# A change to a kernel

A Trainium2 kernel in Tile for eight cores. Each change is traced through the code before it is run; then its result is given, and at the end why.

## The inputs

From the reference program:

~~~python
D_MODEL = 1024
BATCH = 1
SEQ = 256
DEPTH = 4
N_MIXERS = 3
N_A_LAYERS = (DEPTH + 2) // 3
N_B_LAYERS = (DEPTH + 1) // 3
N_C_LAYERS = DEPTH // 3
N_MOD = 9
D_FF = 2816
HEAD_DIM = 64
BLOCK = 128
NORM_EPS = 1e-6
DA_HEADS = D_MODEL // (2 * HEAD_DIM)
DA_V_DIM = 2 * HEAD_DIM
SUBLN_EPS = 1e-5
RW_HEADS = D_MODEL // HEAD_DIM
RW_DECAY_LORA = 64
RW_ICLR_LORA = 64
RW_GATE_LORA = 160
RW_LNX_EPS = 64e-5
SW_Q_HEADS = D_MODEL // HEAD_DIM
SW_KV_HEADS = 2
SW_GROUP = SW_Q_HEADS // SW_KV_HEADS
SW_WINDOW = 128
SW_Q_DIM = SW_Q_HEADS * HEAD_DIM
SW_KV_DIM = SW_KV_HEADS * HEAD_DIM
kernel_name = "hybrid_diffattn_rwkv7_swasink_macaron"
_first_inputs = setup_float32
~~~

The reference program's inputs, by name, type and shape, before any split over the cores:

~~~text
x: bfloat16 [1, 256, 1024]
c: bfloat16 [1, 1024]
norm_g: bfloat16 [4, 3, 1024]
ada_w: bfloat16 [4, 1024, 9216]
ada_b: bfloat16 [4, 9216]
ffn_w_in: bfloat16 [4, 2, 1024, 5632]
ffn_w_out: bfloat16 [4, 2, 2816, 1024]
da_w_qkv: bfloat16 [2, 1024, 3072]
da_w_o: bfloat16 [2, 1024, 1024]
da_q_norm_g: bfloat16 [2, 64]
da_k_norm_g: bfloat16 [2, 64]
da_lambda: bfloat16 [2, 4, 64]
da_subln_g: bfloat16 [2, 128]
rw_mu: bfloat16 [1, 6, 1024]
rw_w_rkv: bfloat16 [1, 3, 1024, 1024]
rw_w_o: bfloat16 [1, 1024, 1024]
rw_decay_w0: bfloat16 [1, 1024]
rw_decay_w1: bfloat16 [1, 1024, 64]
rw_decay_w2: bfloat16 [1, 64, 1024]
rw_iclr_a0: bfloat16 [1, 1024]
rw_iclr_a1: bfloat16 [1, 1024, 64]
rw_iclr_a2: bfloat16 [1, 64, 1024]
rw_gate_g1: bfloat16 [1, 1024, 160]
rw_gate_g2: bfloat16 [1, 160, 1024]
rw_k_k: bfloat16 [1, 1024]
rw_k_a: bfloat16 [1, 1024]
rw_r_k: bfloat16 [1, 16, 64]
rw_lnx_g: bfloat16 [1, 1024]
rw_lnx_b: bfloat16 [1, 1024]
sw_w_qkv: bfloat16 [1, 1024, 1280]
sw_w_o: bfloat16 [1, 1024, 1024]
sw_q_norm_g: bfloat16 [1, 64]
sw_k_norm_g: bfloat16 [1, 64]
sw_sinks: bfloat16 [1, 16]
~~~

## The kernel

This version passes the check below. Parts that the changes do not touch are left out, as marked.

~~~python
import math
import numpy as np
import concourse.bass as bass
import concourse.tile as tile
from concourse import mybir
F32 = mybir.dt.float32
BF = mybir.dt.bfloat16
FH = mybir.dt.float16
AF = mybir.ActivationFunctionType
OP = mybir.AluOpType
AX = mybir.AxisListType
GROUPS = [list(range(8))]
T = 128
ALL = ("core_a", "core_b", "hbm")
KSC = float(2.0 ** 16)
def input_shard_spec():
    return {
        "x": (None, None, ALL),
        "norm_g": (None, None, ALL),
        "ada_w": (None, None, ALL),
        "ada_b": (None, ALL),
        "ffn_w_out": (None, None, ALL, None),
# ... lines 23 to 38 left out
def _const_table():
# ... lines 40 to 42 left out
    def add(name, a):
        nonlocal off
        full = np.zeros((128, a.shape[1]), np.float32)
        full[: a.shape[0]] = a
        cols[name] = (off, a.shape[1])
        parts.append(full)
        off += a.shape[1]
# ... lines 50 to 59 left out
    incl = (j[:, None] <= j[None, :]).astype(np.float32)
    add("amask", np.block([[strict, incl], [strict, incl]]))
    t, s = j[:, None], j[None, :]
    lv = []
# ... lines 64 to 67 left out
    add("lvT", np.concatenate([m.T for m in lv], axis=1))
    return np.concatenate(parts, axis=1).astype(np.float32), cols
def kernel(tc: tile.TileContext, ins: dict, outs: list) -> None:
    nc = tc.nc
    from contextlib import ExitStack
    es = ExitStack()
    V, S, P, PE = nc.vector, nc.scalar, nc.gpsimd, nc.tensor
    cp = es.enter_context(tc.sbuf_pool(name="cp", bufs=1))
    wp = es.enter_context(tc.sbuf_pool(name="wp", bufs=3))
    sb = es.enter_context(tc.sbuf_pool(name="sb", bufs=1))
    pp = es.enter_context(tc.psum_pool(name="pp", bufs=3))
    cnt = [0]
    COMMON = {f"{n}{h}" for n in ("tg", "tu", "fb", "hl", "x2", "ssm", "ssr", "rs", "hn", "msg", "rec", "x", "fe", "hm", "pm", "pr", "y", "xb", "outm") for h in range(2)} | {"modm", "modr"}
    def psum(h=2):
        cnt[0] += 1
        return pp.tile([128, 512], F32, name=f"ps{cnt[0]}", tag=f"ps{h}", bufs=2 if h == 2 else 3)
    cur_pool = [sb]
    def st(shape, dt, tag, bufs=None):
        cnt[0] += 1
        kw = {} if bufs is None else {"bufs": bufs}
        return (sb if tag in COMMON else cur_pool[0]).tile(shape, dt, name=f"{tag}_{cnt[0]}", tag=tag, **kw)
    pid = nc.sync.partition_id()
    vpid = nc.vector.partition_id()
    S.preload_act_table_set("natural_log_exp_and_others")
    hist = []
    SYNC = mybir.DependencyInfo(mybir.DependencyClass.Sync, mybir.DependencyReason.DATA)
    def wload(out, in_, depth=2):
        d = nc.sync.dma_start(out=out, in_=in_)
        if len(hist) >= depth:
            tc.add_manual_dep(d.ins, hist[-depth].ins.name, SYNC, reason="bounded prefetch")
        hist.append(d)
    table, cols = _const_table()
    ctab = nc.inline_tensor(table, name="ctab")
    ct = cp.tile([128, table.shape[1]], F32, name="ct")
    def C(name):
        o, n = cols[name]
        return ct[:, o : o + n]
    R = {}
    tiles = {}
    class Rows:
        def __init__(self, nm, n):
            self.t = cp.tile([n, 128], BF, name=f"rows{nm}")
            self.p = cp.tile([128, n], F32, name=f"prm{nm}")
            self.n, self.nm, self.used = n, nm, 0
        def add(self, eng, name, src, n, dup=False):
            R[name] = (self, self.used)
            for hh in range(2) if dup else (0,):
                dst = self.t[self.used : self.used + n, hh * 64 : hh * 64 + 64] if dup else self.t[self.used : self.used + n, :]
                eng.dma_start(out=dst, in_=src)
            self.used += n
        def finish(self):
            assert self.used == self.n
            ps = pp.tile([128, 128], BF, name=f"pst_{self.nm}", tag="ps2", bufs=2)
            PE.transpose(ps[:, 0 : self.n], self.t[:], identb[0 : self.n, 0 : self.n])
            V.tensor_copy(self.p[:], ps[:, 0 : self.n])
    def PR(name, k=0, n=1):
        r, o = R[name]
        return r.p[:, o + k : o + k + n]
    ra = Rows("a", 56)
    ra.add(nc.sync, "c", ins["c"][0].rearrange("(k p) -> k p", p=128), 8)
    nc.scalar.dma_start(out=ct[:, 0:256], in_=ctab[:, 0:256])
    adaw = {}
    def load_ada(i, depth=2):
        adaw[i] = wp.tile([128, 8, 1152], BF, name=f"adaw{i}", tag="ada", bufs=1)
        src = ins["ada_w"][i].rearrange("(k p) f -> p k f", p=128)
        for k in range(8):
            wload(adaw[i][:, k, :], src[:, k, :], depth)
# ... lines 135 to 137 left out
    xrow = cp.tile([128, 2, 128], BF, name="xrow")
# ... lines 139 to 150 left out
    lamt = cp.tile([128, 2, 4, 64], BF, name="lamt")
# ... lines 152 to 155 left out
    sinkb = cp.tile([128, 2], BF, name="sinkb")
    nc.gpsimd.dma_start(out=sinkb[:], in_=ins["sw_sinks"][0].partition_broadcast(128))
    identb = cp.tile([128, 128], BF, name="identb")
    V.tensor_copy(identb[:], C("ident"))
    kc = cp.tile([128, 8], F32, name="kc")
# ... lines 161 to 163 left out
    def sigmoid(out, in_, bias=None):
        r = slice(0, in_.shape[0])
        S.activation(out, in_, AF.Relu, bias=C40[r] if bias is None else bias)
        S.activation(out, out, AF.Exp, scale=-1.0, bias=C40[r])
        S.activation(out, out, AF.Ln, bias=ONE[r])
        S.activation(out, out, AF.Exp, scale=-1.0)
    ra.finish()
    ce = cp.tile([128, 8], F32, name="ce")
    sigmoid(ce[:], PR("c", 0, 8))
    V.tensor_mul(ce[:], ce[:], PR("c", 0, 8))
    cond = cp.tile([128, 8, 2], BF, name="cond")
    V.tensor_copy(cond[:, :, 0], ce[:])
    V.tensor_sub(cond[:, :, 1], ce[:], cond[:, :, 0])
    coming = {}
    def exchange(out_ap, in_ap, stream, **pat):
        with tc.collective(replica_groups=GROUPS, shared_outs=[out_ap], sems=1, stream=stream) as cc:
            (r,) = cc.sems
            inc = cc.remote_dma_broadcast_einops(out_ap, in_ap, remote_sem=r, **pat)
        assert stream not in coming
        coming[stream] = lambda: cc.wait_inc(r, inc, acquire=[out_ap])
    def arrive(stream):
        coming.pop(stream)()
    def allgather(out_ap, in_ap, pat, stream):
        exchange(out_ap, in_ap, stream, repeat=pat)
    def alltoall(out_ap, in_ap, stream):
        exchange(out_ap, in_ap, stream, rearrange="R p S f -> S p R f")
    MOD = {}
    def do_mod(i):
        ps = psum()
        for b in range(9):
            yield "p", 0.45
            for k in range(8):
                PE.matmul(ps[:, 2 * b : 2 * b + 2], adaw[i][:, k, b * 128 : (b + 1) * 128], cond[:, k, :], start=k == 0, stop=k == 7)
        yield "w", 2.6
        msg = st([128, 9], F32, "modm")
        V.tensor_reduce(msg[:], ps[:, 0:18].rearrange("p (b s) -> p b s", s=2), AX.X, OP.add)
        V.tensor_add(msg[:], msg[:], PR("ada_b", 9 * i, 9))
        rec = st([128, 8, 9], F32, "modr")
        allgather(rec[:], msg[:], "R p b -> S p R b", "C")
        yield "w", 0.6
        arrive("C")
        own = cp.tile([128, 9, 1], F32, name=f"mod{i}")
        view = rec[:].rearrange("p r b -> p (r b)").rearrange("p (j c) -> p j c", c=8)
        V.tensor_copy(own[:], view[:, :, bass.ds(vpid, 1)])
        m = {}
        gsx = cp.tile([128, 6], F32, name=f"gs{i}")
        shb = cp.tile([128, 3, 2, 1], BF, name=f"shb{i}")
        for n in range(3):
            V.tensor_scalar(gsx[:, n : n + 1], own[:, 3 * n + 1, :], 1.0, PR("norm_g", 3 * i + n), OP.add, OP.mult)
            V.tensor_copy(shb[:, n, 0, :], own[:, 3 * n, :])
            V.tensor_tensor(shb[:, n, 1, :], own[:, 3 * n, :], shb[:, n, 0, :], OP.subtract)
            m[n] = (gsx[:, n : n + 1], own[:, 3 * n, :], shb[:, n])
            V.tensor_scalar(gsx[:, 3 + n : 4 + n], own[:, 3 * n + 2, :], 1.0 if n == 1 else 0.5, None, OP.mult)
        m["g"] = [gsx[:, 3 + n : 4 + n] for n in range(3)]
        MOD[i] = m
    W = {}
    ffnbuf = []
    for n in range(2):
        ffnbuf.append((wp.tile([128, 8, 704], BF, name=f"win{n}", bufs=1), wp.tile([128, 3, 1024], BF, name=f"wout{n}", bufs=1)))
        P.memset(ffnbuf[n][1][0:32, 2, :], 0.0)
    def load_ffn(i, j, depth=2):
        win, wo = ffnbuf[(2 * i + j) % 2]
        src = ins["ffn_w_in"][i, j].rearrange("(k p) f -> p k f", p=128)
        for g in range(2):
            for k in range(0, 8, 2):
                wload(win[:, k : k + 2, g * 352 : (g + 1) * 352], src[:, k : k + 2, bass.ds(pid * 352 + g * 2816, 352)], depth)
        for kb in range(2):
            wload(wo[:, kb, :], ins["ffn_w_out"][i, j][kb * 128 : (kb + 1) * 128, :], depth)
        wload(wo[32:128, 2, :], ins["ffn_w_out"][i, j][256:352, :], depth)
        W["ffn", i, j] = (win, wo)
    def kp(ap):
        return ap.rearrange("(k p) f -> p k f", p=128)
    def load_da(j):
        wq = wp.tile([128, 8, 3, 128], BF, name=f"wqkv{j}", tag="wqkv", bufs=1)
        src = kp(ins["da_w_qkv"][j])
        for g in range(3):
            wload(wq[:, :, g, :], src[:, :, bass.ds(pid * 128 + g * 1024, 128)])
        wo = wp.tile([128, 8, 128], BF, name=f"dawo{j}", tag="mixwo", bufs=2)
        wload(wo[:], kp(ins["da_w_o"][j]))
        W["da", j] = (wq, wo)
    def load_rw(w1, wt):
        wr = wt.tile([128, 3, 8, 128], BF, name="wrkv")
        for n in range(3):
            wload(wr[:, n], kp(ins["rw_w_rkv"][0, n]))
        wl = wt.tile([128, 8, 288], BF, name="wlora")
# ... lines 249 to 251 left out
        w2 = w1.tile([128, 4, 128], BF, name="wl2")
# ... lines 253 to 256 left out
        wo = wp.tile([128, 8, 128], BF, name="rwwo", tag="mixwo", bufs=2)
        wload(wo[:], kp(ins["rw_w_o"][0]))
        W['rwprep'] = lambda: rw_prep(w1, wt, wr, wl, w2, wo)
    def rw_prep(w1, wt, wr, wl, w2, wo):
        cur = w1.tile([128, 3, 8, 128], FH, name="wcur")
        prv = w1.tile([128, 3, 8, 128], FH, name="wprv")
        mu = PR("mu", 0, 48).rearrange("p (n k) -> p n k", k=8)
        def mub(n, w):
            return mu[:, n, :].unsqueeze(2).broadcast_to([128, 8, w])
        tmp = wt.tile([128, 8, 160], F32, name="wtmp")
        tmp2 = wt.tile([128, 8, 160], F32, name="wtmp2")
# ... lines 268 to 272 left out
        lcur = w1.tile([128, 8, 288], FH, name="lcur")
        lprv = w1.tile([128, 8, 288], FH, name="lprv")
        lol = w1.tile([128, 2, 8, 64], FH, name="lol")
# ... lines 276 to 285 left out
    def load_sw():
        wq = wp.tile([128, 8, 3, 128], BF, name="wqkvs", tag="wqkv", bufs=1)
        src = kp(ins["sw_w_qkv"][0])
        wload(wq[:, :, 0, :], src[:, :, bass.ds(pid * 128, 128)])
        kv = nc.sync.snap(pid // 4)
        for g in range(2):
            for d in range(2):
                wload(wq[:, :, 1 + g, d * 64 : d * 64 + 64], src[:, :, bass.ds(kv * 64 + (1024 + 128 * g), 64)])
        wo = wp.tile([128, 8, 128], BF, name="swwo", tag="mixwo", bufs=2)
        wload(wo[:], kp(ins["sw_w_o"][0]))
        W["sw"] = (wq, wo)
    def rsqrt(out, in_, scale, eps):
        S.activation(out, in_, AF.Ln, scale=scale, bias=eps)
        S.activation(out, out, AF.Exp, scale=-0.5)
    def split2(dst_hi, dst_lo, src):
        S.copy(dst_hi, src)
        V.tensor_tensor(dst_lo, src, dst_hi, OP.subtract)
    HN = ["A", "B"]
    mixpool = lambda nm: tc.sbuf_pool(name=nm, bufs=1, reuse_waits="tile")
    def ss_exchange(h, x2):
        yield "p", 0.3
        ps = psum(h)
        PE.matmul(ps[0:1, 0:T], C("ones")[:, 0:1], x2[:], start=True, stop=True)
        yield "w", 2.4
        sm = st([1, T], F32, f"ssm{h}")
        V.tensor_copy(sm[:], ps[0:1, 0:T])
        sr = st([8, T], F32, f"ssr{h}")
        allgather(sr[:], sm[:], "R p f -> S (R p) f", "s" + HN[h])
        yield "p", 0.3
        arrive("s" + HN[h])
        ps2 = psum(h)
        PE.matmul(ps2[:, 0:T], C("ones")[0:8, :], sr[:], start=True, stop=True)
        rs = st([128, T], F32, f"rs{h}")
        rsqrt(rs[:], ps2[:, 0:T], 1.0 / 1024, EPS6)
        return rs
    def post_norm_exchange(h, x, mod, dt, split):
        gs, sh, shb = mod
        ns = 2 if split else 1
        msg = st([128, ns, T + 1], dt, f"msg{h}")
        V.tensor_scalar(msg[:, 0, 0:T], x, gs, None, OP.mult)
        x2 = st([128, T], F32, f"x2{h}")
        S.activation(x2[:], x, AF.Square)
        if split:
            V.scalar_tensor_tensor(msg[:, 1, 0:T], x, gs, msg[:, 0, 0:T], OP.mult, OP.subtract)
            V.tensor_copy(msg[:, :, T : T + 1], shb)
        else:
            V.tensor_copy(msg[:, 0, T : T + 1], sh)
        rec = st([128, 8, ns, T + 1], dt, f"rec{h}")
        allgather(rec[:].rearrange("p r s f -> p r (s f)"), msg[:].rearrange("p s f -> p (s f)"), "R p f -> S p R f", HN[h])
        yield "w", 0.4
        rs = yield from ss_exchange(h, x2)
        arrive(HN[h])
        return rec, rs
    def norm_exchange(h, x, mod, dt, prevcol):
        gs, sh, _ = mod
        x2 = st([128, T], F32, f"x2{h}")
        S.activation(x2[:], x, AF.Square)
        yield "w", 0.4
        rs = yield from ss_exchange(h, x2)
        yield "w", 4.0
        hn = st([128, T], F32, f"hn{h}")
        V.tensor_tensor(hn[:], x, rs[:], OP.mult)
        msg = st([128, 2, T + 1], dt, f"msg{h}")
        V.tensor_scalar(hn[:], hn[:], gs, sh, OP.mult, OP.add)
        split2(msg[:, 0, 1:], msg[:, 1, 1:], hn[:])
        if prevcol is None:
            V.memset(msg[:, :, 0:1], 0.0)
        else:
            V.tensor_copy(msg[:, :, 0:1], prevcol)
        rec = st([128, 8, 2, T + 1], dt, f"rec{h}")
        allgather(rec[:].rearrange("p r s f -> p r (s f)"), msg[:].rearrange("p s f -> p (s f)"), "R p f -> S p R f", HN[h])
        return msg, rec
    def out_proj(h, o_f32, wo, x, g):
        msg = st([128, 2, T], BF, f"msg{h}")
        split2(msg[:, 0, :], msg[:, 1, :], o_f32)
        rec = st([128, 8, 2, T], BF, f"rec{h}")
        allgather(rec[:].rearrange("p r s f -> p r (s f)"), msg[:].rearrange("p s f -> p (s f)"), "R p f -> S p R f", HN[h])
        yield "w", 2.6
        yield "p", 1.1
        arrive(HN[h])
        ps = psum(h)
        for k in range(8):
            for s in range(2):
                PE.matmul(ps[:, 0:T], wo[:, k, :], rec[:, k, s, :], start=k == 0 and s == 0, stop=k == 7 and s == 1)
        xn = st([128, T], F32, f"x{h}", bufs=3)
        V.scalar_tensor_tensor(xn[:], ps[:, 0:T], g, x, OP.mult, OP.add)
        yield "w", 0.3
        return xn[:]
    def scaled(h, ps, rs, n, dst):
        V.tensor_tensor(dst, ps[:, 0 : n * (T + 1)].rearrange("p (n f) -> p n f", n=n)[:, :, 0:T], rs[:].unsqueeze(1).broadcast_to([128, n, T]), OP.mult)
    def shcol(ps, n):
        return ps[:, 0 : n * (T + 1)].rearrange("p (n f) -> p n f", n=n)[:, :, T]
    def ffn(h, i, j, x, split):
        mod = MOD[i][2 * j]
        g = MOD[i]["g"][2 * j]
        win, wo = W["ffn", i, j]
        ns = 2 if split else 1
        rec, rs = yield from post_norm_exchange(h, x, mod, BF, split)
        pg, pu = psum(h), psum(h)
        T1 = T + 1
        fb = st([128, 9], F32, f"fb{h}")
        e = st([128, 3, T], F32, f"fe{h}")
        for (pt, base) in ((pg, 0), (pu, 352)):
            for m, c0 in enumerate((0, 128, 224)):
                yield "p", 0.6 * ns
                for k in range(8):
                    for s in range(ns):
                        PE.matmul(pt[:, m * T1 : (m + 1) * T1], win[:, k, base + c0 : base + c0 + 128], rec[:, k, s, :], start=k == 0 and s == 0, stop=k == 7 and s == ns - 1)
            if base == 0:
                tg = st([128, 3, T], F32, f"tg{h}")
                scaled(h, pg, rs, 3, tg[:])
                V.tensor_copy(fb[:, 0:3], shcol(pg, 3))
                V.tensor_scalar(fb[:, 3:6], shcol(pg, 3), 40.0, None, OP.add)
                for m in range(3):
                    sigmoid(e[:, m], tg[:, m], fb[:, 3 + m : 4 + m])
        tu = st([128, 3, T], F32, f"tu{h}")
        scaled(h, pu, rs, 3, tu[:])
        V.tensor_copy(fb[:, 6:9], shcol(pu, 3))
        hm = st([128, ns, 384], BF, f"hm{h}")
        for m in range(3):
            V.scalar_tensor_tensor(e[:, m], tg[:, m], fb[:, m : m + 1], e[:, m], OP.add, OP.mult)
            if split:
                V.scalar_tensor_tensor(e[:, m], tu[:, m], fb[:, 6 + m : 7 + m], e[:, m], OP.add, OP.mult)
                split2(hm[:, 0, m * T : (m + 1) * T], hm[:, 1, m * T : (m + 1) * T], e[:, m])
            else:
                V.scalar_tensor_tensor(hm[:, 0, m * T : (m + 1) * T], tu[:, m], fb[:, 6 + m : 7 + m], e[:, m], OP.add, OP.mult)
        yield "w", 1.4 if split else 1.0
        dt = F32 if split else BF
        msg = st([128, 8, T], dt, f"pm{h}", bufs=1)
        for q in range(2):
            py = psum(h)
            for m in range(4):
                yield "p", 0.25 * ns
                for kb in range(3):
                    for s in range(ns):
                        PE.matmul(py[:, m * T : (m + 1) * T], wo[:, kb, (4 * q + m) * 128 : (4 * q + m + 1) * 128], hm[:, s, kb * T : (kb + 1) * T], start=kb == 0 and s == 0, stop=kb == 2 and s == ns - 1)
            dst = msg[:, 4 * q : 4 * q + 4, :].rearrange("p a f -> p (a f)")
            (S.copy if q == 0 else V.tensor_copy)(dst, py[:, :])
        done("ffn", i, j)
        rc = st([128, 8, T], dt, f"pr{h}", bufs=1)
        alltoall(rc[:], msg[:], HN[h])
        yield "w", 3.4 if split else 2.4
        xn = st([128, T], F32, f"x{h}", bufs=3)
        if split:
            arrive(HN[h])
            y = st([128, T], F32, f"y{h}")
            V.tensor_reduce(y[:], rc[:].rearrange("p r f -> p f r"), AX.X, OP.add)
            V.scalar_tensor_tensor(xn[:], y[:], g, x, OP.mult, OP.add)
            yield "w", 1.5
        else:
            yield "p", 0.6
            arrive(HN[h])
            ps = psum(h)
            for r in range(8):
                PE.matmul(ps[:, 0:T], identb[:], rc[:, r, :], start=r == 0, stop=r == 7)
            V.scalar_tensor_tensor(xn[:], ps[:, 0:T], g, x, OP.mult, OP.add)
            yield "w", 0.3
        return xn[:]
    def qknorm(h, t3, gq, gk):
        qk = t3[:, 0:2, :].rearrange("p n f -> p (n f)")
        sq = st([128, 2 * T], F32, f"sq{h}")
        S.activation(sq[:], qk, AF.Square)
        yield "w", 0.5
        yield "p", 0.5
        pm = psum(h)
        PE.matmul(pm[:, 0 : 2 * T], C("bones"), sq[:], start=True, stop=True)
        rs = st([128, 2 * T], F32, f"qrs{h}")
        rsqrt(rs[:], pm[:, 0 : 2 * T], 1.0, EPS6)
        yield "w", 1.2
        qz = st([128, 2, T], F32, f"qz{h}")
        V.memset(qz[64:128, 0, :], 0.0)
        V.memset(qz[0:64, 1, :], 0.0)
        for c in range(2):
            a = slice(64 * c, 64 * c + 64)
            V.scalar_tensor_tensor(qz[a, c, :], t3[a, 0, :], gq[a], rs[a, 0:T], OP.mult, OP.mult)
        kn = st([128, T], F32, f"kn{h}")
        V.scalar_tensor_tensor(kn[:], t3[:, 1, :], gk, rs[:, T : 2 * T], OP.mult, OP.mult)
        yield "w", 0.5
        return qz, kn
    def pe_t(h, dst, src, eng):
        ps = psum(h)
        PE.transpose(ps[:, 0:128], src, C("ident"))
        if eng is S:
            S.copy(dst, ps[:, 0:128])
        else:
            eng.tensor_copy(dst, ps[:, 0:128])
    LAM = {}
    def do_lam(j, li):
        pr = cp.tile([128, 2, 64], F32, name=f"lp{j}")
        for a in range(2):
            V.tensor_tensor(pr[:, a, :], lamt[:, j, 2 * a, :], lamt[:, j, 2 * a + 1, :], OP.mult)
        s2 = cp.tile([128, 2], F32, name=f"ls{j}")
        V.tensor_reduce(s2[:], pr[:], AX.X, OP.add)
        S.activation(s2[:], s2[:], AF.Exp)
        nl = cp.tile([128, 2], F32, name=f"nl{j}")
        V.tensor_tensor(nl[:, 0:1], s2[:, 1:2], s2[:, 0:1], OP.subtract)
        V.tensor_scalar(nl[:, 0:1], nl[:, 0:1], -li, None, OP.add)
        V.tensor_scalar(nl[:, 1:2], PR("subln", j), 1.0 - li, None, OP.mult)
        LAM[j] = nl
    KV = {}
    def qkv(h, i, x, wq, dt, split):
        ns = 2 if split else 1
        rec, rs = yield from post_norm_exchange(h, x, MOD[i][1], dt, split)
        pq = psum(h)
        T1 = T + 1
        for g in range(3):
            yield "p", 0.6 * ns
            for k in range(8):
                for s in range(ns):
                    PE.matmul(pq[:, g * T1 : (g + 1) * T1], wq[:, k, g, :], rec[:, k, s, :], start=k == 0 and s == 0, stop=k == 7 and s == ns - 1)
        t3 = st([128, 3, T], F32, f"t3{h}")
        scaled(h, pq, rs, 3, t3[:])
        tb = st([128, 3], F32, f"tb{h}")
        V.tensor_copy(tb[:], shcol(pq, 3))
        V.tensor_tensor(t3[:], t3[:], tb[:].unsqueeze(2).broadcast_to([128, 3, T]), OP.add)
        yield "w", 1.2
        return t3
    def da(h, i, x, split):
        j = i // 3
        wq, wo = W["da", j]
        t3 = yield from qkv(h, i, x, wq, BF, split)
        qz, kn = yield from qknorm(h, t3, PR("daq", j), PR("dak", j))
        yield "p", 0.3
        vt = st([128, 128], F32, f"vt{h}")
        pe_t(h, vt[:], t3[:, 2, :], S)
        KV["da", j, h] = (kn, vt)
        yield "g", lambda: ("da", j, 0) in KV
        blocks = [KV["da", j, hh] for hh in range(h + 1)]
        nk = 128 * len(blocks)
# ... lines 515 to 525 left out
        sm = st([128, 8], F32, f"smx{h}")
# ... lines 527 to 544 left out
        po = psum(h)
# ... lines 546 to 551 left out
        pm = psum(h)
        PE.matmul(pm[:, 0:T], C("ones"), sq[:], start=True, stop=True)
        rs = st([128, T], F32, f"ors{h}")
        rsqrt(rs[:], pm[:, 0:T], 1.0 / 128, EPS5)
        yield "w", 0.8
        o = st([128, T], F32, f"of{h}")
        V.scalar_tensor_tensor(o[:], po[:, 0:T], LAM[j][:, 1:2], rs[:], OP.mult, OP.mult)
        xn = yield from out_proj(h, o[:], wo, x, MOD[i]["g"][1])
        return xn
    def swa(h, i, x):
        wq, wo = W["sw"]
# ... lines 563 to 565 left out
        ps = psum(h)
# ... lines 567 to 571 left out
        KV["sw", h] = (kn, vz)
        yield "g", lambda: ("sw", 0) in KV
        blocks = [KV["sw", hh] for hh in range(h + 1)]
        nk = 128 * len(blocks)
# ... lines 576 to 582 left out
        for c in range(2):
            if h:
                V.tensor_tensor(sc[:, c, 0:128], pv[:, c, 0:128], C("pmask"), OP.add)
            V.tensor_tensor(sc[:, c, nk - 128 : nk], pv[:, c, nk - 128 : nk], C("cmask"), OP.add)
        sm = st([128, 12], F32, f"swm{h}")
        V.tensor_reduce(sm[:, 0:2], sc[:], AX.X, OP.max)
        V.scalar_tensor_tensor(sm[:, 0:2], sm[:, 0:2], 0.125, sinkb[:], OP.mult, OP.max)
        V.tensor_scalar(sm[:, 2:4], sm[:, 0:2], -1.0, None, OP.mult)
        yield "w", 1.8
        for c in range(2):
            S.activation(sc[:, c, :], sc[:, c, :], AF.Exp, scale=0.125, bias=sm[:, 2 + c : 3 + c], accum_out=sm[:, 4 + c : 5 + c])
        V.tensor_tensor(sm[:, 6:8], sinkb[:], sm[:, 0:2], OP.subtract)
        S.activation(sm[:, 6:8], sm[:, 6:8], AF.Exp)
        yield "w", 1.0
        V.tensor_tensor(sm[:, 6:8], sm[:, 6:8], sm[:, 4:6], OP.add)
        V.reciprocal(sm[:, 8:10], sm[:, 6:8])
        aT = st([128, 2, len(blocks), 128], F32, f"saT{h}")
        for c in range(2):
            V.tensor_scalar(sc[:, c, :], sc[:, c, :], sm[:, 8 + c : 9 + c], None, OP.mult)
        yield "w", 0.8
        for c in range(2):
            yield "p", 0.3 * len(blocks)
            for b in range(len(blocks)):
                pe_t(h, aT[:, c, b, :], sc[:, c, b * 128 : (b + 1) * 128], S if b else V)
        yield "w", 0.4
        yield "p", 0.6 * len(blocks)
        po = psum(h)
# ... lines 610 to 616 left out
        xn = yield from out_proj(h, o[:], wo, x, MOD[i]["g"][1])
        return xn
    RW = {}
    def rwkv(h, i, x):
        cur, prv, lcur, lprv, lol, w2, wo = W["rw"]
        yield "g", lambda: h == 0 or "prev" in RW
        msg, rec = yield from norm_exchange(h, x, MOD[i][1], FH, RW.get("prev"))
        if h == 0:
            pcol = cp.tile([128, 2, 1], FH, name="rwprev")
            V.tensor_copy(pcol[:], msg[:, :, T : T + 1])
            RW["prev"] = pcol[:]
            ng = cp.tile([128, 3], F32, name="rwneg")
            V.tensor_scalar(ng[:, 0:1], PR("rw_decay_w0"), 40.0, None, OP.add)
            V.tensor_scalar(ng[:, 1:2], PR("rw_iclr_a0"), 40.0, None, OP.add)
            V.tensor_scalar(ng[:, 2:3], PR("rw_k_a"), -1.0, 1.0, OP.mult, OP.add)
            s0 = cp.tile([128, 128], F32, name="rws0")
            V.memset(s0[:], 0.0)
            RW["neg"] = ng
            RW["S"] = {0: s0[:]}
        ng = RW["neg"]
        cu = slice(1, T + 1)
        pv = slice(0, T)
        yield "w", 2.4
        arrive(HN[h])
        pl2 = psum(h)
        pl = pl2[:, 3 * T : 4 * T]
        for k in range(8):
            if k % 2 == 0:
                yield "p", 0.7
            for q, (wt, wlo, sl) in enumerate(((lcur, lol[:, 0], cu), (lprv, lol[:, 1], pv))):
                PE.matmul(pl[0:64, 0:T], wt[:, k, 0:64], rec[:, k, 0, sl], start=k == 0 and q == 0, stop=False)
                PE.matmul(pl[0:64, 0:T], wt[:, k, 0:64], rec[:, k, 1, sl], start=False, stop=False)
                PE.matmul(pl[0:64, 0:T], wlo[:, k, :], rec[:, k, 0, sl], start=False, stop=k == 7 and q == 1)
        th = st([64, T], F32, f"rw_th{h}")
        V.tensor_scalar(th[:], pl[0:64, 0:T], 2.0, None, OP.mult)
# ... lines 652 to 655 left out
        for mo, c0, cw in ((0, 64, 64), (1, 128, 128), (2, 256, 32)):
            yield "p", 1.1
            for k in range(8):
                PE.matmul(pl2[0:cw, mo * T : (mo + 1) * T], lcur[:, k, c0 : c0 + cw], rec[:, k, 0, cu], start=k == 0, stop=False)
                PE.matmul(pl2[0:cw, mo * T : (mo + 1) * T], lprv[:, k, c0 : c0 + cw], rec[:, k, 0, pv], start=False, stop=k == 7)
            if mo == 0:
                al = st([64, T], F32, f"x2{h}")
                V.tensor_copy(al[:], pl2[0:64, 0:T])
                split2(ths[:, 1, 0, :], ths[:, 1, 1, :], al[:])
        gg = st([128, 2, T], F32, f"fe{h}")
        ggb = st([128, 2, T], FH, f"rw_ggb{h}")
        pr = psum(h)
        for n in range(3):
            yield "p", 1.1
            for k in range(8):
                PE.matmul(pr[:, n * T : (n + 1) * T], cur[:, n, k, :], rec[:, k, 0, cu], start=k == 0, stop=False)
                PE.matmul(pr[:, n * T : (n + 1) * T], prv[:, n, k, :], rec[:, k, 0, pv], start=False, stop=k == 7)
            if n == 0:
                pd = psum(h)
                for q in range(2):
                    for s in range(2):
                        PE.matmul(pd[:, q * T : (q + 1) * T], w2[0:64, q, :], ths[:, q, s, :], start=s == 0, stop=s == 1)
                wa = st([128, 2, T], F32, f"tg{h}")
                for q in range(2):
                    sigmoid(wa[:, q, :], pd[:, q * T : (q + 1) * T], ng[:, q : q + 1])
# ... lines 681 to 683 left out
                rf = st([128, 2, T], F32, f"rf{h}")
                S.copy(rf[:, 0, :], pr[:, 0:T])
            if n == 1:
                kr = st([128, T], F32, f"y{h}")
                S.copy(kr[:], pr[:, T : 2 * T])
                kk = st([128, 2, T], F32, f"rw_kk{h}")
                V.tensor_scalar(kk[:, 0, :], kr[:], PR("rw_k_k"), None, OP.mult)
                S.activation(kk[:, 1, :], kk[:, 0, :], AF.Square)
        vx = st([128, 64 + T], F32, f"vx{h}")
        V.memset(vx[:, 0:64], 0.0)
        S.copy(vx[:, 64:], pr[:, 2 * T : 3 * T])
        yield "p", 0.5
        PE.matmul(pd[:, 2 * T : 3 * T], w2[:, 2, :], ggb[:, 0, :], start=True, stop=False)
# ... lines 697 to 700 left out
        PE.matmul(pk[:, 0:T], C("bones"), kk[:, 1, :], start=True, stop=True)
        lw = st([128, T], F32, f"rs{h}")
        V.tensor_scalar(lw[:], wa[:, 0, :], -math.exp(-0.5), None, OP.mult)
        a = wa[:, 1, :]
        L = st([128, 2, T], F32, f"hm{h}")
# ... lines 706 to 708 left out
        V.tensor_tensor(L[:, 1, :], L[:, 0, :], lw[:], OP.subtract)
        Pm = st([128, 3, T], F32, f"tu{h}")
        S.activation(Pm[:, 0:2, :], L[:], AF.Exp)
        S.activation(Pm[:, 2, :], L[:, 0, :], AF.Exp, scale=-1.0)
        yield "w", 1.4
        kn = st([128, T], F32, f"hn{h}")
        V.tensor_scalar(kn[:], pk[:, 0:T], 64.0, 1e-24, OP.mult, OP.max)
        S.activation(kn[:], kn[:], AF.Ln, scale=KSC)
# ... lines 717 to 722 left out
        ar = st([128, 2, 2, 64], F32, f"ar{h}")
        bk = st([128, 2, 2, 64], F32, f"bk{h}")
        def ch(ap):
            return ap.rearrange("p (c t) -> p c t", c=2)
        V.scalar_tensor_tensor(ar[:, :, 0, :], ch(kk[:, 0, :]), -1.0, ch(Pm[:, 1, :]), OP.mult, OP.mult)
        V.tensor_tensor(kk[:, 1, :], kk[:, 0, :], a, OP.mult)
        V.tensor_tensor(bk[:, :, 0, :], ch(kk[:, 1, :]), ch(Pm[:, 2, :]), OP.mult)
        V.tensor_tensor(bk[:, :, 1, :], ch(kf[:]), ch(Pm[:, 2, :]), OP.mult)
        V.tensor_tensor(ar[:, :, 1, :], ch(rf[:, 0, :]), ch(Pm[:, 0, :]), OP.mult)
        bz = st([128, 2, 2, 128], F32, f"pm{h}")
        V.memset(bz[64:128, 0], 0.0)
        V.memset(bz[0:64, 1], 0.0)
        for hd in range(2):
            rr = slice(64 * hd, 64 * hd + 64)
            S.copy(bz[rr, hd].rearrange("p c f -> p (c f)"), bk[rr].rearrange("p c s t -> p (c s t)"))
        yield "w", 1.6
        yield "p", 1.0
        arf = [ar[:, c].rearrange("p s t -> p (s t)") for c in range(2)]
        pa = psum(h)
        for hd in range(2):
            for c in range(2):
                q = hd * 2 + c
                PE.matmul(pa[:, q * 128 : (q + 1) * 128], bz[:, hd, c, :], arf[c], start=True, stop=True)
        AT = st([128, 4, 128], F32, f"pr{h}")
        V.tensor_tensor(AT[:], pa[:, :].rearrange("p (q f) -> p q f", q=4), C("amask").unsqueeze(1).broadcast_to([128, 4, 128]), OP.mult)
        yield "p", 0.6
        pn = psum(h)
        for hd in range(2):
            for c in range(2):
                q = hd * 2 + c
                PE.matmul(pn[0:64, q * 64 : (q + 1) * 64], ar[:, c, 0, :], bz[:, hd, c, 0:64], start=True, stop=True)
        def b4(ap):
            return ap.unsqueeze(1).broadcast_to([64, 4, 64])
        id4 = b4(C("ident")[0:64, 0:64])
        X = st([64, 4, 64], F32, f"rw_X{h}", bufs=2)
        XT = st([64, 4, 64], F32, f"XT{h}", bufs=2)
        V.tensor_tensor(X[:], pn[0:64, 0:256].rearrange("p (q f) -> p q f", q=4), b4(C("m2")[0:64, :]), OP.mult)
        V.tensor_tensor(X[:], X[:], id4, OP.add)
        NT = {}
        def ntl(l):
            NT[l] = st([64, 4, 64], F32, f"rw_NT{h}", bufs=2)
            V.tensor_tensor(NT[l][:], AT[0:64, :, 0:64], b4(C("lvT")[0:64, l * 64 : (l + 1) * 64]), OP.mult)
        ntl(0)
        V.tensor_tensor(XT[:], NT[0][:], id4, OP.add)
# ... lines 767 to 769 left out
        for l in range(1, 6):
# ... lines 771 to 776 left out
            Y = st([64, 4, 64], F32, f"rw_Y{h}")
# ... lines 778 to 784 left out
            if l < 5:
# ... lines 786 to 789 left out
                X = Xn
            V.tensor_tensor(XTn[:].rearrange("p q f -> p (q f)"), XT[:].rearrange("p q f -> p (q f)"), p2[0:64, 256:512], OP.add)
            XT = XTn
            yield "w", 0.6
            if l in (2, 3):
# ... lines 795 to 808 left out
                V0[c], SAV[c], BT[c] = v0, sv, bt
        yield "g", lambda: h in RW["S"]
        Sst = RW["S"][h]
        po = psum(h)
        for c in range(2):
# ... lines 814 to 816 left out
            for hd in range(2):
                PE.matmul(pw[0:64, hd * 64 : hd * 64 + 64], AT[:, hd * 2 + c, 0:64], V0[c][:, hd * 64 : hd * 64 + 64], start=False, stop=hd == 1)
            wsb = st([64, 128], F32, f"rw_th{h}")
            V.tensor_copy(wsb[:], pw[0:64, 0:128])
# ... lines 821 to 846 left out
        pm = psum(h)
# ... lines 848 to 857 left out
        rs = st([128, T], F32, f"rs{h}")
# ... lines 859 to 861 left out
        yield "w", 0.8
        V.tensor_tensor(o[:], o[:], rs[:], OP.mult)
        V.tensor_scalar(o[:], o[:], PR("rw_lnx_g"), PR("rw_lnx_b"), OP.mult, OP.add)
        V.tensor_tensor(o[:], o[:], bn[:], OP.add)
        V.tensor_tensor(o[:], o[:], gt[:], OP.mult)
        xn = yield from out_proj(h, o[:], wo, x, MOD[i]["g"][1])
        return xn
    counts = {}
    hooks = {}
    background = []
    mixes = {}
    def done(*key):
        counts[key] = counts.get(key, 0) + 1
        if counts[key] == 2 and key in hooks:
            hooks[key]()
    def open_mix(i):
        if i not in mixes:
            mixes[i] = ExitStack()
            cur_pool[0] = mixes[i].enter_context(mixpool(f"mix{i}"))
    rwst = ExitStack()
    rwt_st = ExitStack()
    def close_mix(i):
# ... lines 884 to 886 left out
        if i == 0:
            rwp = rwst.enter_context(mixpool("rww"))
            rwt = rwt_st.enter_context(mixpool("rwt"))
            load_rw(rwp, rwt)
            def prep():
                yield "w", 6.0
                yield from W["rwprep"]()
                rwt_st.close()
                W["rwready"] = True
            background.append(prep())
    def after_ffn0(i):
        if i == 3:
            return
        def bg():
            yield from do_mod(i + 1)
            if i < 2:
                load_ada(i + 2)
# ... lines 904 to 910 left out
    for i in range(4):
        hooks["ffn", i, 0] = lambda i=i: after_ffn0(i)
        hooks["mix", i] = lambda i=i: close_mix(i)
        if i < 3:
            hooks["ffn", i, 1] = lambda i=i: load_ffn(i + 1, 1)
    def half(h):
        pst = pp.tile([128, 128], BF, name=f"pstx{h}", tag=f"ps{h}", bufs=3)
# ... lines 918 to 921 left out
        for i in range(4):
            yield "g", lambda i=i: i in MOD and ("ffn", i, 0) in W
            x = yield from ffn(h, i, 0, x, i <= 1)
            yield "g", lambda i=i: i == 0 or (counts.get(("mix", i - 1)) == 2 and "rwready" in W)
            open_mix(i)
            if i % 3 == 0:
                x = yield from da(h, i, x, i == 0)
            elif i == 1:
                yield "g", lambda: "rw" in W
                x = yield from rwkv(h, i, x)
            else:
                x = yield from swa(h, i, x)
            done("mix", i)
            yield "g", lambda i=i: ("ffn", i, 1) in W
            x = yield from ffn(h, i, 1, x, i == 0)
        xb = st([128, T], BF, f"xb{h}")
        V.tensor_copy(xb[:], x)
        yield "w", 0.3
        yield "p", 0.2
        pst = pp.tile([128, 128], BF, name=f"psto{h}", tag=f"ps{h}", bufs=3)
        PE.transpose(pst[:], xb[:], identb[:])
        om = st([128, 128], BF, f"outm{h}")
        V.tensor_copy(om[:], pst[:])
        orr = st([128, 8, 128], BF, f"pr{h}")
        allgather(orr[:], om[:], "R p f -> S p R f", HN[h])
        yield "w", 1.5
        arrive(HN[h])
        nc.sync.dma_start(out=outs[0][0, h * 128 : (h + 1) * 128, :].rearrange("t (r f) -> t r f", r=8), in_=orr[:])
    class Stream:
        def __init__(self, gen, t):
            self.gen, self.t, self.live = gen, t, True
            self.nxt = ("w", 0.0)
        def step(self):
            try:
                self.nxt = next(self.gen)
            except StopIteration:
                self.live = False
    load_ffn(0, 0, 4)
    load_da(0)
    ET = mybir.EngineType
    with tc.manual_schedule(engines={ET.PE, ET.DVE, ET.Activation, ET.Pool}):
        rb.finish()
        do_lam(0, 0.8 - 0.6)
# ... lines 965 to 972 left out
        while any(s.live for s in main):
            bgs = [s for s in bgs if s.live]
            while background:
                bgs.append(Stream(background.pop(0), now + 1.0))
            best = None
            for s in main + bgs:
                if not s.live:
                    continue
                kind, d = s.nxt
                if kind == "g":
                    if not d():
                        continue
                    s.t = max(s.t, now)
                    s.nxt = (kind, d) = ("w", 0.0)
                start = max(s.t, pe_free) if kind == "p" else s.t
                if best is None or start < best[0]:
                    best = (start, s)
# ... lines 990 to 995 left out
            s.step()
    es.close()
~~~

## The check

Each version is built for the chip and then run in the instruction-level simulator with its race detector on. The run must end, and the outputs must be finite and agree with the reference within bounds. A version can fail by a data race, a semaphore race, a deadlock, NaN or inf, wrong values, a read of memory that it has not written, or a refusal by the build. The simulator fills memory that was never written with NaN and refuses most reads of bytes that still belong to an earlier tile. Tile gives a tile its slot at its first write; tiles of one tag take their slots in the order in which the code first writes them, while other ready work may be reordered; a deadlock over slots is found when the kernel is built.

## Change 1, to the kernel above

~~~diff
--- before.py
+++ after.py
@@ -77,7 +77,7 @@
     sb = es.enter_context(tc.sbuf_pool(name="sb", bufs=1))
     pp = es.enter_context(tc.psum_pool(name="pp", bufs=3))
     cnt = [0]
-    COMMON = {f"{n}{h}" for n in ("tg", "tu", "fb", "hl", "x2", "ssm", "ssr", "rs", "hn", "msg", "rec", "x", "fe", "hm", "pm", "pr", "y", "xb", "outm") for h in range(2)} | {"modm", "modr"}
+    COMMON = {f"{n}{h}" for n in ("omsg", "tg", "tu", "fb", "hl", "x2", "ssm", "ssr", "rs", "hn", "msg", "rec", "x", "fe", "hm", "pm", "pr", "y", "xb", "outm") for h in range(2)} | {"modm", "modr"}
     def psum(h=2):
         cnt[0] += 1
         return pp.tile([128, 512], F32, name=f"ps{cnt[0]}", tag=f"ps{h}", bufs=2 if h == 2 else 3)
@@ -174,19 +174,24 @@
     cond = cp.tile([128, 8, 2], BF, name="cond")
     V.tensor_copy(cond[:, :, 0], ce[:])
     V.tensor_sub(cond[:, :, 1], ce[:], cond[:, :, 0])
+    recbuf = [cp.tile([128, 8 * 2 * (T + 1)], BF, name=f"recbuf{h}") for h in range(2)]
+    prbuf = [cp.tile([128, 8 * T], F32, name=f"prbuf{h}") for h in range(2)]
+    ssbuf = [cp.tile([8, T], F32, name=f"ssbuf{h}") for h in range(2)]
+    modbuf = cp.tile([128, 8, 9], F32, name="modbuf")
+    NX = 78
+    cc = es.enter_context(
+        tc.collective(replica_groups=GROUPS, shared_outs=[t[:] for t in recbuf + prbuf + ssbuf + [modbuf]], sems=NX, stream="x")
+    )
+    used = [0]
     coming = {}
-    def exchange(out_ap, in_ap, stream, **pat):
-        with tc.collective(replica_groups=GROUPS, shared_outs=[out_ap], sems=1, stream=stream) as cc:
-            (r,) = cc.sems
-            inc = cc.remote_dma_broadcast_einops(out_ap, in_ap, remote_sem=r, **pat)
-        assert stream not in coming
-        coming[stream] = lambda: cc.wait_inc(r, inc, acquire=[out_ap])
-    def arrive(stream):
-        coming.pop(stream)()
-    def allgather(out_ap, in_ap, pat, stream):
-        exchange(out_ap, in_ap, stream, repeat=pat)
-    def alltoall(out_ap, in_ap, stream):
-        exchange(out_ap, in_ap, stream, rearrange="R p S f -> S p R f")
+    def send(key, out_ap, in_ap, **pat):
+        sem = cc.sems[used[0]]
+        used[0] += 1
+        inc = cc.remote_dma_broadcast_einops(out_ap, in_ap, remote_sem=sem, **pat)
+        coming[key] = (sem, inc, out_ap)
+    def arrive(key):
+        sem, inc, out_ap = coming.pop(key)
+        cc.wait_inc(sem, inc, acquire=[out_ap])
     MOD = {}
     def do_mod(i):
         ps = psum()
@@ -198,8 +203,8 @@
         msg = st([128, 9], F32, "modm")
         V.tensor_reduce(msg[:], ps[:, 0:18].rearrange("p (b s) -> p b s", s=2), AX.X, OP.add)
         V.tensor_add(msg[:], msg[:], PR("ada_b", 9 * i, 9))
-        rec = st([128, 8, 9], F32, "modr")
-        allgather(rec[:], msg[:], "R p b -> S p R b", "C")
+        rec = modbuf
+        send("C", rec[:], msg[:], repeat="R p b -> S p R b")
         yield "w", 0.6
         arrive("C")
         own = cp.tile([128, 9, 1], F32, name=f"mod{i}")
@@ -302,6 +307,13 @@
         V.tensor_tensor(dst_lo, src, dst_hi, OP.subtract)
     HN = ["A", "B"]
     mixpool = lambda nm: tc.sbuf_pool(name=nm, bufs=1, reuse_waits="tile")
+    def room(buf, dt, ns, f):
+        ap = buf[:].bitcast(dt)
+        return ap[:, 0 : 8 * ns * f].rearrange("p (r s f) -> p r s f", r=8, s=ns)
+    def gather(key, h, buf, msg, dt, ns, f):
+        rec = room(buf, dt, ns, f)
+        send(f"{key}{h}", rec.rearrange("p r s f -> p r (s f)"), msg[:].rearrange("p s f -> p (s f)"), repeat="R p f -> S p R f")
+        return rec
     def ss_exchange(h, x2):
         yield "p", 0.3
         ps = psum(h)
@@ -309,10 +321,10 @@
         yield "w", 2.4
         sm = st([1, T], F32, f"ssm{h}")
         V.tensor_copy(sm[:], ps[0:1, 0:T])
-        sr = st([8, T], F32, f"ssr{h}")
-        allgather(sr[:], sm[:], "R p f -> S (R p) f", "s" + HN[h])
+        sr = ssbuf[h]
+        send(f"s{h}", sr[:], sm[:], repeat="R p f -> S (R p) f")
         yield "p", 0.3
-        arrive("s" + HN[h])
+        arrive(f"s{h}")
         ps2 = psum(h)
         PE.matmul(ps2[:, 0:T], C("ones")[0:8, :], sr[:], start=True, stop=True)
         rs = st([128, T], F32, f"rs{h}")
@@ -330,11 +342,10 @@
             V.tensor_copy(msg[:, :, T : T + 1], shb)
         else:
             V.tensor_copy(msg[:, 0, T : T + 1], sh)
-        rec = st([128, 8, ns, T + 1], dt, f"rec{h}")
-        allgather(rec[:].rearrange("p r s f -> p r (s f)"), msg[:].rearrange("p s f -> p (s f)"), "R p f -> S p R f", HN[h])
+        rec = gather("z", h, recbuf[h], msg, dt, ns, T + 1)
         yield "w", 0.4
         rs = yield from ss_exchange(h, x2)
-        arrive(HN[h])
+        arrive(f"z{h}")
         return rec, rs
     def norm_exchange(h, x, mod, dt, prevcol):
         gs, sh, _ = mod
@@ -352,17 +363,14 @@
             V.memset(msg[:, :, 0:1], 0.0)
         else:
             V.tensor_copy(msg[:, :, 0:1], prevcol)
-        rec = st([128, 8, 2, T + 1], dt, f"rec{h}")
-        allgather(rec[:].rearrange("p r s f -> p r (s f)"), msg[:].rearrange("p s f -> p (s f)"), "R p f -> S p R f", HN[h])
-        return msg, rec
+        return msg, gather("z", h, recbuf[h], msg, dt, 2, T + 1)
     def out_proj(h, o_f32, wo, x, g):
-        msg = st([128, 2, T], BF, f"msg{h}")
+        msg = st([128, 2, T], BF, f"omsg{h}")
         split2(msg[:, 0, :], msg[:, 1, :], o_f32)
-        rec = st([128, 8, 2, T], BF, f"rec{h}")
-        allgather(rec[:].rearrange("p r s f -> p r (s f)"), msg[:].rearrange("p s f -> p (s f)"), "R p f -> S p R f", HN[h])
+        rec = gather("y", h, prbuf[h], msg, BF, 2, T)
         yield "w", 2.6
         yield "p", 1.1
-        arrive(HN[h])
+        arrive(f"y{h}")
         ps = psum(h)
         for k in range(8):
             for s in range(2):
@@ -382,6 +390,8 @@
         ns = 2 if split else 1
         rec, rs = yield from post_norm_exchange(h, x, mod, BF, split)
         pg, pu = psum(h), psum(h)
+        dt = F32 if split else BF
+        rc = room(prbuf[h], dt, 1, T)[:, :, 0, :]
         T1 = T + 1
         fb = st([128, 9], F32, f"fb{h}")
         e = st([128, 3, T], F32, f"fe{h}")
@@ -410,7 +420,6 @@
             else:
                 V.scalar_tensor_tensor(hm[:, 0, m * T : (m + 1) * T], tu[:, m], fb[:, 6 + m : 7 + m], e[:, m], OP.add, OP.mult)
         yield "w", 1.4 if split else 1.0
-        dt = F32 if split else BF
         msg = st([128, 8, T], dt, f"pm{h}", bufs=1)
         for q in range(2):
             py = psum(h)
@@ -422,19 +431,18 @@
             dst = msg[:, 4 * q : 4 * q + 4, :].rearrange("p a f -> p (a f)")
             (S.copy if q == 0 else V.tensor_copy)(dst, py[:, :])
         done("ffn", i, j)
-        rc = st([128, 8, T], dt, f"pr{h}", bufs=1)
-        alltoall(rc[:], msg[:], HN[h])
+        send(f"y{h}", rc, msg[:], rearrange="R p S f -> S p R f")
         yield "w", 3.4 if split else 2.4
         xn = st([128, T], F32, f"x{h}", bufs=3)
         if split:
-            arrive(HN[h])
+            arrive(f"y{h}")
             y = st([128, T], F32, f"y{h}")
-            V.tensor_reduce(y[:], rc[:].rearrange("p r f -> p f r"), AX.X, OP.add)
+            V.tensor_reduce(y[:], rc.rearrange("p r f -> p f r"), AX.X, OP.add)
             V.scalar_tensor_tensor(xn[:], y[:], g, x, OP.mult, OP.add)
             yield "w", 1.5
         else:
             yield "p", 0.6
-            arrive(HN[h])
+            arrive(f"y{h}")
             ps = psum(h)
             for r in range(8):
                 PE.matmul(ps[:, 0:T], identb[:], rc[:, r, :], start=r == 0, stop=r == 7)
@@ -637,7 +645,7 @@
         cu = slice(1, T + 1)
         pv = slice(0, T)
         yield "w", 2.4
-        arrive(HN[h])
+        arrive(f"z{h}")
         pl2 = psum(h)
         pl = pl2[:, 3 * T : 4 * T]
         for k in range(8):
@@ -729,7 +737,8 @@
         V.tensor_tensor(bk[:, :, 0, :], ch(kk[:, 1, :]), ch(Pm[:, 2, :]), OP.mult)
         V.tensor_tensor(bk[:, :, 1, :], ch(kf[:]), ch(Pm[:, 2, :]), OP.mult)
         V.tensor_tensor(ar[:, :, 1, :], ch(rf[:, 0, :]), ch(Pm[:, 0, :]), OP.mult)
-        bz = st([128, 2, 2, 128], F32, f"pm{h}")
+        bzat = st([128, 8, 128], F32, f"pm{h}")
+        bz = bzat[:, 0:4, :].rearrange("p (a b) f -> p a b f", a=2)
         V.memset(bz[64:128, 0], 0.0)
         V.memset(bz[0:64, 1], 0.0)
         for hd in range(2):
@@ -743,8 +752,8 @@
             for c in range(2):
                 q = hd * 2 + c
                 PE.matmul(pa[:, q * 128 : (q + 1) * 128], bz[:, hd, c, :], arf[c], start=True, stop=True)
-        AT = st([128, 4, 128], F32, f"pr{h}")
-        V.tensor_tensor(AT[:], pa[:, :].rearrange("p (q f) -> p q f", q=4), C("amask").unsqueeze(1).broadcast_to([128, 4, 128]), OP.mult)
+        AT = bzat[:, 4:8, :]
+        V.tensor_tensor(AT, pa[:, :].rearrange("p (q f) -> p q f", q=4), C("amask").unsqueeze(1).broadcast_to([128, 4, 128]), OP.mult)
         yield "p", 0.6
         pn = psum(h)
         for hd in range(2):
@@ -942,11 +951,11 @@
         PE.transpose(pst[:], xb[:], identb[:])
         om = st([128, 128], BF, f"outm{h}")
         V.tensor_copy(om[:], pst[:])
-        orr = st([128, 8, 128], BF, f"pr{h}")
-        allgather(orr[:], om[:], "R p f -> S p R f", HN[h])
+        orr = room(recbuf[h], BF, 1, 128)[:, :, 0, :]
+        send(f"y{h}", orr, om[:], repeat="R p f -> S p R f")
         yield "w", 1.5
-        arrive(HN[h])
-        nc.sync.dma_start(out=outs[0][0, h * 128 : (h + 1) * 128, :].rearrange("t (r f) -> t r f", r=8), in_=orr[:])
+        arrive(f"y{h}")
+        nc.sync.dma_start(out=outs[0][0, h * 128 : (h + 1) * 128, :].rearrange("t (r f) -> t r f", r=8), in_=orr)
     class Stream:
         def __init__(self, gen, t):
             self.gen, self.t, self.live = gen, t, True
~~~

### Trace

1. Hunks in order.
 - `COMMON` gains `omsg0/1`.
 - Five kinds of persistent `cp` tiles appear: `recbuf{h}` [128,2064] BF, `prbuf{h}` [128,1024] F32, `ssbuf{h}` [8,128] F32, `modbuf` [128,8,9] F32. One `tc.collective` with `sems=78` stays open until `es.close()`. `send`/`arrive` replace `exchange`.
 - `do_mod` receives into `modbuf`, key `C`.
 - `room` and `gather` are new views and a send helper.
 - `ss_exchange` uses `ssbuf[h]`, key `s{h}`.
 - `post_norm_exchange` and `norm_exchange` use `recbuf[h]`, key `z{h}`.
 - `out_proj` uses source tag `omsg{h}` and receives into `prbuf[h]`, key `y{h}`.
 - `ffn` takes `rc` from `prbuf[h]`; `dt` moves up.
 - `rwkv` waits on `z{h}`; `bz` and `AT` share one `pm{h}` tile.
 - `half` receives the output in `recbuf[h]`, key `y{h}`.

2. Does the semaphore count fit? Per half, each layer runs ffn, mixer, ffn, each with one z, one s and one y: 4·3·3 = 36, plus the final output send = 37. Two halves give 74. `do_mod` runs for i = 0..3 (`after_ffn0` returns at 3): 4. Total 78, so `cc.sems[used[0]]` ends at index 77. Of the 256 on the core some are reserved; 78 beside Tile's 27 leaves room.

3. Can one semaphore serve two exchanges? `used[0] += 1` gives each send its own, and each is waited on once with its own `inc`. No increment of another exchange can meet a wait, and nothing is cleared between uses. No semaphore race arises from the count.

4. Can `coming[key]` be overwritten before it is popped? z0: sent in `post_norm_exchange`, popped at its end; in `rwkv` popped by `arrive(f"z{h}")` after `norm_exchange` returns. y0: sent and popped inside `ffn` or `out_proj`, and for the output in `half`. s0: within `ss_exchange`. C: `do_mod(i+1)` starts only after both halves finish ffn (i,0), which itself needs MOD[i]. Each key is empty when next sent.

5. View sizes. `recbuf`: 8·2·129 = 2064 elements of 2 bytes, for BF and FH alike. `prbuf` as BF: 4096 bytes = 2048 = 8·2·128; as F32: 8·128 = 1024. `orr`: 8·128 = 1024 of 2064. `rc` and `orr` drop the size-1 `s` dimension by `[:, :, 0, :]`, leaving [128,8,128]. All within bounds and element-aligned.

6. The main question: each exchange formerly opened its own collective; now one opening serves many writes to the same remote bytes. Can core A write z(n+1) into core B's `recbuf` while B's TensorE still reads z(n)? A's z(n+1) message is `x` times `gs`, and `x` comes after A's `arrive(f"y{h}")`, which needs all eight cores' y(n). B's y(n) message in `ffn` is `msg` from `py`, from `hm`, from `pg` and `pu`, hence from every matmul that reads `rec`. In `qkv` all three g groups feed `t3`, then scores and values, then `out_proj`. In `rwkv` the pl, pl2 and pr products all reach `o` (decay, iclr, gate, r, k, v) before `out_proj`. So B's reads precede B's y(n), which precedes A's z(n+1). The data chain closes it.

7. The same for `prbuf`: A's y(n+1) follows A's arrival of z(n+1) from all cores. B's z(n+1) is made from `xn`, which follows B's `V.tensor_reduce` over `rc` or its eight identity matmuls, or all sixteen matmuls in `out_proj`. For `rwkv` z comes from `hn`, made from `x` as well. Ordered.

8. `ssbuf`: A's s(n+1) is made from `x` after y(n) arrived. B's y(n) uses `scaled(..., rs)` or `hn`, both after the matmul reading `sr`. Ordered. The first trip has no predecessor; the collective's opening covers it.

9. `modbuf`: here the message does not depend on x by data, since it is made from `adaw` and `cond`. What holds A's C(i+1) until B has read C(i)? On A, `do_mod(i+1)`'s `V.tensor_reduce` is emitted after `done("ffn", i, 0)` of both halves, after the DVE copies of `py`. `manual_schedule` lists DVE, and the Trainium skill states that VectorE's queue is strict FIFO. Those copies wait on matmuls that waited for z from every core, and B's z for ffn (i,0) is scaled by `gsx`, read out of B's `modbuf` through `own`. The order holds for i = 0, 1, 2 through the engine queue, a thinner chain than the others but present.

10. The last send: `orr` goes to `recbuf[h]` under y. A sends it after y of ffn (3,1) arrived, so B's z reads of ffn (3,1) are done, by step 6. The output DMA reads `orr` after `arrive`.

11. Source tiles: can `msg{h}` be rewritten while the send still reads it? Its next tile is written after y(n) arrived from every core, which implies every core took z(n); Tile also tracks the send as a reader. `omsg{h}` and `pm{h}` are guarded by the following z in the same way.

12. `bzat`: [128,8,128] F32 equals the split `pm{h}` slot, 4096 bytes. `bz` takes q 0..3, `AT` q 4..7. Each half of `bz` is memset or copied before its matmul, and `AT` is fully written before `AT[0:64, :, 0:64]`. The next `pm{h}` tile is first written in ffn (1,1), after `o`. No overlap with a live reader, and no unwritten byte is read in the printed lines.

13. Does one stream `"x"` deadlock where five existed? All cores emit the same order, and every wait is emitted after the sends it needs, so emission order is itself a possible execution. In-order issue cannot form a cycle. Slots are no issue for persistent bufs=1 tiles, which are never reallocated.

14. Space: removed `rec`, `pr`, `ssr`, `modr` match the new cp tiles byte for byte in the printed lines; only `omsg` adds 512 bytes per half. Small growth. `input_shard_spec`, `_const_table`, `load_rw`, `rw_prep`, `swa`, `close_mix`, `after_ffn0` and part of `half` are partly hidden and are not judged.

15. Weighing: no printed line shows a fault. The riskiest access is the second C broadcast into `modbuf`, closed by DVE order after the ffn copies that need every core's z. The Trainium skill does not say how a long-open collective treats reused shared outputs, which leaves doubt. The forecast is that the version passes; the alternative would be a race.

Verdict before the run: it passes the check (chance of passing: 68 in 100).

### Result

The version passed the check.

## Why change 1 passed

A near version failed with a data race:

~~~text
concourse.bass_interp.WorkerRaceCondition: Worker process crashed during simulation: 1 (exit code 1), 2 (exit code 1), 3 (exit code 1), 4 (exit code 1), 5 (exit code 1), 6 (exit code 1), 7 (exit code 1), 8 (exit code 1)
Worker 1 raised bass_rust.RaceCondition: Multi-core race on prbuf0_176: prior op issued by core 0, current op issued by core 1 (detected on core 0)
WRITE(prbuf0_176) without proper synchronization with prior op READ(prbuf0_176) which is core 0 PE instruction #5155, but this WRITE is only synchronized with core 0 PE instructions through #5151.
[cut]
~~~

From that version to this one:

~~~diff
--- before.py
+++ after.py
@@ -952,5 +952,5 @@
         om = st([128, 128], BF, f"outm{h}")
         V.tensor_copy(om[:], pst[:])
-        orr = room(prbuf[h], BF, 1, 128)[:, :, 0, :]
+        orr = room(recbuf[h], BF, 1, 128)[:, :, 0, :]
         send(f"y{h}", orr, om[:], repeat="R p f -> S p R f")
         yield "w", 1.5
~~~

The place that the near version broke is the last send of `half`. `cc.wait_inc` makes this core's later uses of the acquired buffer wait, so with one collective left open and no other signal between the cores, a peer's reads are ordered only by data that the peer sends back.

Core 1 builds `om` from `x`, whose matmuls over `rc` waited for every core's y of the last ffn. Core 0 made that y from `hm`, so after its `pg` and `pu` matmuls over `recbuf[h]`. `orr = room(recbuf[h], BF, 1, 128)[:, :, 0, :]` therefore overwrites bytes that every core has finished reading.

The near version put `orr` in `prbuf[h]`. Core 0's last reads there, `PE.matmul(ps[:, 0:T], identb[:], rc[:, r, :], ...)`, come after core 0's y was sent, and no later z returns from core 0 before the output send. The message agrees: core 1's WRITE on `prbuf0_176` against core 0's PE READ #5155, synchronized only through #5151. It names no source line, but every earlier PE read of `prbuf0` precedes a z that core 0 sent and core 1 waited for, so the reader is among the identity matmuls of half 0's last ffn. The rule comes from the code and the settled meaning of `wait_inc`; the message confirms it. A chip was not run.

The trace in hindsight. The forecast was right. Step 10 decided it: the output send follows y of ffn (3,1), and every core's y follows its `recbuf` reads, by the chain of step 6. Step 1 miscounts: it says five kinds of persistent tiles, but the diff adds four, `recbuf`, `prbuf`, `ssbuf` and `modbuf`. Step 4 is loose: `do_mod(i+1)` may start once both halves have called `done("ffn", i, 0)`, which is before the y of that ffn has arrived. Neither slip changes the outcome. The other counts hold: 36 + 1 = 37 per half, 74 + 4 = 78 sends; 2064 two-byte elements in `recbuf` and 1024 F32 elements in `prbuf`. Step 15 ranked `modbuf` riskiest, while the near run shows that the last send breaks with one buffer name changed. Step 7's argument, a z between two y sends, would not have covered that send; step 10 treated it apart. Steps 2 and 9 rest partly on left-out lines, the first `do_mod` call and part of `after_ffn0`. The pass settles step 15's doubt about reused shared outputs for the checker, not for the chip.

To carry over. When per-exchange collectives become persistent receive buffers, check for each send, the last one above all, that the sender has already received something every peer produced after its final read of that buffer.
